# A change to a kernel

A Trainium2 kernel in Tile. Each change is traced through the code before it is run; then its result is given, and at the end why.

## The inputs

From the reference program:

~~~python
D_MODEL = 1024
BATCH = 1
SEQ = 1024
DEPTH = 1
DEC_BATCH = 8
DEC_SEQ = 4
PAST_LEN = 8192
PAGE_SIZE = 128
D_LRU = D_MODEL // 2
LRU_BLOCKS = 8
LRU_BW = D_LRU // LRU_BLOCKS
CONV_W = 4
LRU_C = 8.0
D_RWKV = D_MODEL - D_LRU
RWKV_HEAD = 64
RWKV_HEADS = D_RWKV // RWKV_HEAD
R_DECAY = 64
R_ICLR = 64
R_GATE = 128
D_MIX = D_LRU + D_RWKV
RWKV_PROJ_W = 3 * D_RWKV + R_DECAY + R_ICLR + R_GATE
IN_W = 2 * D_LRU + RWKV_PROJ_W
D_FF = 256 * ((8 * D_MODEL // 3 + 255) // 256)
N_MOD = 9
NORM_EPS = 1e-6
GN_EPS = 64e-5
L2_EPS = 1e-12
kernel_name = "hybrid_rglru_rwkv7_adaln_step"
~~~

The reference program's inputs, by name, type and shape:

~~~text
x_prompt: float32 [1, 1024, 1024]
x_sample: float32 [8, 4, 1024]
c_prompt: float32 [1, 1024]
c_sample: float32 [8, 1024]
state_lru_conv: float32 [1, 8, 3, 512]
state_lru_h: float32 [1, 8, 512]
state_rwkv_shift: float32 [1, 8, 1792]
state_rwkv_wkv: float32 [1, 8, 8, 64, 64]
w_ada: float32 [1, 1024, 9216]
b_ada: float32 [1, 9216]
ffn1_norm: float32 [1, 1024]
ffn1_w_gate: float32 [1, 1024, 2816]
ffn1_w_up: float32 [1, 1024, 2816]
ffn1_w_down: float32 [1, 2816, 1024]
mix_norm: float32 [1, 1024]
w_in: float32 [1, 1024, 2816]
w_out: float32 [1, 1024, 1024]
lru_conv_w: float32 [1, 4, 512]
lru_conv_b: float32 [1, 512]
lru_wx: float32 [1, 8, 64, 64]
lru_bx: float32 [1, 512]
lru_wa: float32 [1, 8, 64, 64]
lru_ba: float32 [1, 512]
lru_lambda: float32 [1, 512]
rwkv_mu: float32 [1, 1792]
rwkv_w0: float32 [1, 512]
rwkv_w2: float32 [1, 64, 512]
rwkv_a0: float32 [1, 512]
rwkv_a2: float32 [1, 64, 512]
rwkv_g2: float32 [1, 128, 512]
rwkv_k_k: float32 [1, 512]
rwkv_k_a: float32 [1, 512]
rwkv_r_k: float32 [1, 8, 64]
rwkv_ln_w: float32 [1, 512]
rwkv_ln_b: float32 [1, 512]
ffn2_norm: float32 [1, 1024]
ffn2_w_gate: float32 [1, 1024, 2816]
ffn2_w_up: float32 [1, 1024, 2816]
ffn2_w_down: float32 [1, 2816, 1024]
final_norm: float32 [1024]
~~~

## The kernel

This version passes the check below. Parts that the changes do not touch are left out, as marked.

~~~python
import numpy as np
from contextlib import ExitStack
import concourse.bass as bass
import concourse.tile as tile
from concourse import mybir
F32 = mybir.dt.float32
F32R = mybir.dt.float32r
AF = mybir.ActivationFunctionType
ALU = mybir.AluOpType
PSUM = bass.MemoryType.PSUM
D, NP, NB, TS = 1024, 1024, 8, 4
T = NP + NB * TS
KD = D // 128
DFF = 2816
NH = DFF // 128
C0 = 352
# ... lines 17 to 23 stand in the diff
L2_EPS = 1e-12
V_N1, V_NM, V_N2, V_NF = 72, 80, 88, 96
V_CW, V_CB, V_BX, V_BA, V_LAM = 104, 120, 124, 128, 132
V_MU, V_W0, V_A0, V_KK, V_KA, V_RK, V_LNW, V_LNB = 136, 150, 154, 158, 162, 166, 170, 174
def trunk(tc, a):
    nc = tc.nc
    es = ExitStack()
    const = es.enter_context(tc.tile_pool(name="const", bufs=1, reuse_waits="tile"))
    W_, PL_, m = {}, {}, {}
    def split(raw, hi, lo):
        nc.scalar.activation(hi, raw, AF.Copy)
        nc.vector.tensor_tensor(lo, raw, hi.bitcast(F32), op=ALU.subtract)
    def weight(src):
        r = W_["r"].tile([128, 1024], F32, tag="wr", name="wr")
        nc.sync.dma_start(r, src)
        h = W_["s"].tile([128, 1024], F32R, tag="wh", name="wh")
        l = W_["s"].tile([128, 1024], F32R, tag="wl", name="wl")
        split(r, h, l)
        return h, l
    def mm3(ps, parts):
        n = len(parts)
        for i, (wh, wl, xh, xl) in enumerate(parts):
            nc.tensor.matmul(ps, wh, xl, start=(i == 0), stop=False)
            nc.tensor.matmul(ps, wl, xh, start=False, stop=False)
            nc.tensor.matmul(ps, wh, xh, start=False, stop=(i == n - 1))
    vec = const.tile([128, 178], F32, name="vec")
    nc.sync.dma_start(vec, a["vec"])
    cT = const.tile([128, KD, 32], F32, name="cT")
    nc.vector.memset(cT, 0.0)
    ctr = const.tile([128, KD, 9], F32, name="ctr")
# ... lines 54 to 62 left out
    hp = es.enter_context(tc.tile_pool(name="hp", bufs=1, reuse_waits="tile"))
    mod = const.tile([128, 72, 9], F32, name="mod")
    E = const.tile([128, 9], F32, name="E")
    nc.vector.tensor_tensor(E, ident[:, 0:9], ident[:, 32:41], op=ALU.add)
    nc.vector.tensor_tensor(E, E, ident[:, 64:73], op=ALU.add)
    nc.vector.tensor_tensor(E, E, ident[:, 96:105], op=ALU.add)
    def ada(b, pp, sp):
        t0, st = (b, KD) if b < KD else (2 * b, 1)
        ps = pp.tile([128, 256], F32, tag="sm", name="adaps")
# ... lines 72 to 79 left out
        r = sp.tile([128, 256], F32, tag="adar", name="adar")
        nc.scalar.activation(r, ps, AF.Copy)
        pt = pp.tile([128, 2, 9], F32, tag="sm", name="adat")
# ... lines 83 to 90 left out
    def rstd_of(ci, pp, sp):
        c, n = CH[ci]
        acc = sp.tile([128, n], F32, tag="t", name="nacc")
        for k in range(KD):
            if k == 0:
                nc.scalar.activation(acc, x[:, 0, c:c + n], AF.Square)
            else:
                sq = sp.tile([128, n], F32, tag="t", name="nsq")
                nc.scalar.activation(sq, x[:, k, c:c + n], AF.Square)
                nc.vector.tensor_tensor(acc, acc, sq, op=ALU.add)
        ps = pp.tile([128, n], F32, tag="sm", name="nps")
        nc.tensor.matmul(ps, ones, acc, start=True, stop=True)
        sd = sp.tile([128, n], F32, tag="t", name="nsd")
        nc.scalar.activation(sd, ps, AF.Sqrt, bias=eps)
        rs = sp.tile([128, n], F32, tag="rs", name="nrs")
        nc.vector.reciprocal(rs, sd)
        return rs
    def norm(k, ci, rs, sc, i_sh, hh, hl, sp):
        c, n = CH[ci]
        np_ = n if ci < 2 else PL
        t = sp.tile([128, n], F32, tag="t", name="nt")
        sh = mod[:, 8 * i_sh + k, :]
        nc.vector.scalar_tensor_tensor(t[:, 0:np_], x[:, k, c:c + np_], sc[:, k, 0:1], rs[:, 0:np_],
                                       op0=ALU.mult, op1=ALU.mult)
        nc.scalar.activation(hh[:, k, c:c + np_], t[:, 0:np_], AF.Identity, bias=sh[:, 0:1])
        nc.vector.scalar_tensor_tensor(hl[:, k, c:c + np_], t[:, 0:np_], sh[:, 0:1],
                                       hh[:, k, c:c + np_].bitcast(F32), op0=ALU.add, op1=ALU.subtract)
        if np_ < n:
            ts = t[:, np_:n]
            tk = ts.rearrange("p (b s) -> p b s", b=NB)
            nc.vector.tensor_tensor(ts, x[:, k, NP:T], rs[:, np_:n], op=ALU.mult)
            nc.vector.tensor_tensor(tk, tk, sc[:, k, 1:9].unsqueeze(2).to_broadcast([128, NB, TS]), op=ALU.mult)
            nc.vector.tensor_tensor(tk, tk, sh[:, 1:9].unsqueeze(2).to_broadcast([128, NB, TS]), op=ALU.add)
            nc.scalar.activation(hh[:, k, NP:T], ts, AF.Copy)
            nc.vector.tensor_tensor(hl[:, k, NP:T], ts, hh[:, k, NP:T].bitcast(F32), op=ALU.subtract)
    def acc_x(ps, ci, ob, g, gs):
        c, n = CH[ci]
        np_ = n if ci < 2 else PL
        nc.vector.scalar_tensor_tensor(x[:, ob, c:c + np_], ps[:, 0:np_], g[:, ob, 0:1], x[:, ob, c:c + np_],
                                       op0=ALU.mult, op1=ALU.add)
        if np_ < n:
            sv = sacc[:, ob, :].rearrange("p (b s) -> p b s", b=NB)
            nc.vector.tensor_tensor(sacc[:, ob, :], ps[:, np_:n], sacc[:, ob, :], op=ALU.add)
    sacc = const.tile([128, KD, 32], F32, name="sacc")
    def add_samples(g):
        for ob in range(KD):
            sv = sacc[:, ob, :].rearrange("p (b s) -> p b s", b=NB)
            nc.vector.tensor_tensor(sv, sv, g[:, ob, 1:9].unsqueeze(2).to_broadcast([128, NB, TS]), op=ALU.mult)
# ... lines 139 to 146 stand in the diff
                next(bg, None)
                wu = weight(a[pre + "_w_up"][m])
                next(bg, None)
                fh = hid.tile([128, T], F32R, tag="fh", name="fh")
                fl = hid.tile([128, T], F32R, tag="fl", name="fl")
                hid_t.append((fh, fl))
                for ci, (c, n) in enumerate(CH):
                    pg = pp.tile([128, n], F32, tag="mm", name="pg")
                    pu = pp.tile([128, n], F32, tag="mm", name="pu")
                    for ps, w in ((pg, wg), (pu, wu)):
                        mm3(ps, [(w[0][:, 128 * k:128 * k + 128], w[1][:, 128 * k:128 * k + 128],
                                  hh[:, k, c:c + n], hl[:, k, c:c + n]) for k in range(KD)])
                    sg = sp.tile([128, n], F32, tag="t", name="sg")
                    nc.scalar.activation(sg, pg, AF.Silu)
                    hf = sp.tile([128, n], F32, tag="t", name="hf")
                    nc.vector.tensor_tensor(hf, pu, sg, op=ALU.mult)
                    split(hf, fh[:, c:c + n], fl[:, c:c + n])
            wd = []
            for m in ms:
                wd.append(weight(a[pre + "_w_down"][m]))
                next(bg, None)
            last = ms[-1] == NH - 1
            jobs = [(ob, ci) for ci in range(3) for ob in range(KD)]
            for ob, ci in jobs:
                c, n = CH[ci]
                ps = pp.tile([128, n], F32, tag="mm", name="pd")
                mm3(ps, [(wd[j][0][:, 128 * ob:128 * ob + 128], wd[j][1][:, 128 * ob:128 * ob + 128],
# ... lines 174 to 180 stand in the diff
    dAR = dram.tile([4, 128, 2, T], F32, name="dar")
    dBV = dram.tile([4, 128, T], F32, name="dbv")
    dT = dram.tile([4, 2, NP, 32], F32, name="dt")
    dTs = [[dram.tile([32 * 32 + 64], F32, name=f"dts{h}{p}") for p in range(2)] for h in range(4)]
    def smp(ap, w=TS):
        return ap.rearrange("p (b s) -> p b s", s=w)
    def chk(ap, w=32):
        return ap.rearrange("p (c s) -> p c s", s=w)
    def mixer_consts():
        m = {}
        w2 = PL_['mc'].tile([128, 512], F32, name="w2a2")
        nc.sync.dma_start(w2, a["w2a2"])
        m["w2"] = w2
        g2 = PL_['mc'].tile([128, 512], F32, name="g2w")
        nc.sync.dma_start(g2, a["g2"])
        m["g2"] = g2
        for n, sh in (("cmask", [128, 64]), ("smask", [32, 64]), ("bmask", [128, NB]), ("shiftT", [128, 14, NB]),
                      ("convT", [128, 4, NB, 3]), ("h0T", [128, 4, NB])):
            m[n] = PL_['mc'].tile(sh, F32, name=n)
            nc.sync.dma_start(m[n], a[n])
        rst = PL_['mc'].tile([128, T], mybir.dt.bfloat16, name="rst")
        nc.vector.memset(rst, 1.0)
        nc.vector.memset(rst[:, 0:NP:32], 0.0)
        nc.vector.memset(rst[:, NP:T:TS], 0.0)
        m["rst"] = rst
        bo = PL_['mc'].tile([128, 128], F32, name="bo")
# ... lines 207 to 210 left out
        hv = PL_['mc'].tile([128, 178], F32, name="hv")
        nc.vector.tensor_scalar(hv, vec, 0.5, None, op0=ALU.mult)
        m["hv"] = hv
        om = PL_['mc'].tile([128, 14], F32, name="om")
        nc.vector.tensor_scalar(om, vec[:, V_MU:V_MU + 14], -1.0, 1.0, op0=ALU.mult, op1=ALU.add)
        m["om"] = om
        oka = PL_['mc'].tile([128, 4], F32, name="oka")
        nc.vector.tensor_scalar(oka, hv[:, V_KA:V_KA + 4], -1.0, 1.0, op0=ALU.mult, op1=ALU.add)
        m["oka"] = oka
        m["shO"] = PL_['mc'].tile([128, 14, 9], F32, name="shO")
        m["cvO"] = PL_['mc'].tile([128, 4, 9, 3], F32, name="cvO")
        m["hO"] = PL_['mc'].tile([128, 4, 9], F32, name="hO")
        m["pc"] = PL_['mc'].tile([128, NC, 4], F32, name="pc")
        m["pcs"] = PL_['mc'].tile([128, 4, NB], F32, name="pcs")
        e2 = PL_['mc'].tile([128, 1], F32, name="gneps")
# ... lines 226 to 228 left out
        t = [PL_['mc'].tile([128, 4], F32, name=f"spt{i}") for i in range(5)]
# ... lines 230 to 248 left out
            w = PL_['mc'].tile([128, 4, 128], F32, name=n)
# ... lines 250 to 257 left out
        for ci, (c, n) in enumerate(CH):
            ps = P.tile([128, n], F32, tag="mm", name="pj")
# ... lines 260 to 276 left out
        for ci, c, n, ps in proj(wi):
# ... lines 278 to 285 left out
    def rwkv_prep(hp_, wa):
# ... lines 287 to 289 left out
        for ci, (c, n) in enumerate(CH):
# ... lines 291 to 306 left out
        nc.vector.tensor_copy(m["pcs"][:, hp_, :].unsqueeze(2), Ps[:, :, 4:5])
# ... lines 308 to 310 left out
        rn = PL_['sm_'].tile([128, 9, 2], F32, tag="rn", name="rn")
# ... lines 312 to 331 left out
        AR = ARt()
# ... lines 333 to 345 left out
        for s0 in (0, 4, 8):
            ns, nch = (4, 4) if s0 < 8 else (1, 1)
            n = 32 * nch
            for par in range(2):
                pg = P.tile([128, 8, 64], F32, tag="q", name="pgm")
                for s in range(ns):
                    for kb, src in ((0, kt), (1, bt)):
                        for c in range(nch):
                            t0 = 128 * (s0 + s) + 32 * c
# ... lines 355 to 357 left out
                gm = PL_['sm_'].tile([128, 8, 64], F32, tag="gm", name="gm")
# ... lines 359 to 366 left out
        rk = PL_['sm_'].tile([128, 128], F32, tag="rk", name="rk")
        nc.vector.tensor_scalar(rk, m["bo"], col(vec, V_RK), None, op0=ALU.mult)
        v_ = shifted(8 + hp_, 16 + hp_)
        bv = S("bv")
        for ci, (c, n) in enumerate(CH):
# ... lines 372 to 375 left out
        for s in range(9):
            n = 128 if s < 8 else 32
            pt = P.tile([128, 3, 128], F32, tag="q", name="ptr")
            for j, src in enumerate((kt, bt, v_)):
                nc.tensor.transpose(pt[0:n, j, :], src[:, 128 * s:128 * s + n], ident)
            kb = PL_['sm_'].tile([128, 2, 3, 64], F32, tag="kbv", name="kbv")
            nc.scalar.activation(kb[0:n].rearrange("p a j v -> p j a v"), pt[0:n].rearrange("p j (a v) -> p j a v", a=2), AF.Copy)
            nc.sync.dma_start(dKBV[hp_, 128 * s:128 * s + n], kb[0:n].rearrange("p a j v -> p a (j v)"))
    def inverse(b):
        M = S("Mt", 1024).rearrange("p (s t) -> p s t", t=32)
        Tt = S("Tt", 1024)
        tmp = S("tm", 1024)
        T3 = Tt.rearrange("p (s t) -> p s t", t=32)
        for h2 in range(2):
            for par in range(2):
                q = 32 * (2 * h2 + par)
                nc.sync.dma_start(M[q:q + 32], dG[2 * b + h2, par].rearrange("(c s) f -> c s f", s=32)[:, :, 64:96])
        nc.vector.memset(Tt, 0.0)
        nc.vector.memset(Tt[:, 0:1024:33], 1.0)
        for t in range(1, 32):
            tv = tmp[:, 0:t * t].rearrange("p (i j) -> p i j", j=t)
            nc.vector.tensor_tensor(tv, T3[:, 0:t, 0:t], M[:, 0:t, t].unsqueeze(1).to_broadcast([128, t, t]), op=ALU.mult)
            nc.vector.tensor_reduce(T3[:, 0:t, t:t + 1], tv, axis=mybir.AxisListType.X, op=ALU.add)
        for h2 in range(2):
            for par in range(2):
                q = 32 * (2 * h2 + par)
                nc.sync.dma_start(dT[2 * b + h2, par].rearrange("(c s) t -> c s t", s=32), T3[q:q + 32])
    def diag4(flat, off, pitch):
        w = 4 * pitch + 4
        return flat[off:off + NB * w].rearrange("(b x) -> b x", x=w)[:, 0:4 * pitch].rearrange("b (s y) -> b s y", y=pitch)[:, :, 0:4]
    def inverse_s():
        z = PL_['sm_'].tile([32, 32], F32, tag="zs", name="zs")
        nc.vector.memset(z, 0.0)
        M = PL_['sm_'].tile([64, 4, 4], F32, tag="Ms", name="Ms")
        Tt = PL_['sm_'].tile([64, 4, 4], F32, tag="Tts", name="Tts")
        tmp = PL_['sm_'].tile([64, 4, 4], F32, tag="tms", name="tms")
        for h in range(4):
            for par in range(2):
                q = 16 * h + 8 * par
                nc.sync.dma_start(dTs[h][par][0:1024].rearrange("(s f) -> s f", f=32), z)
                nc.sync.dma_start(M[q:q + 8], diag4(dGs[h][par], 64, 128))
        nc.vector.memset(Tt, 0.0)
        nc.vector.memset(Tt.rearrange("p s t -> p (s t)")[:, 0:16:5], 1.0)
        for t in range(1, 4):
            tv = tmp[:, 0:t, 0:t]
            nc.vector.tensor_tensor(tv, Tt[:, 0:t, 0:t], M[:, 0:t, t].unsqueeze(1).to_broadcast([64, t, t]), op=ALU.mult)
            nc.vector.tensor_reduce(Tt[:, 0:t, t:t + 1], tv, axis=mybir.AxisListType.X, op=ALU.add)
        for h in range(4):
            for par in range(2):
                q = 16 * h + 8 * par
                nc.sync.dma_start(diag4(dTs[h][par], 0, 32), Tt[q:q + 8])
    QS = [(q, q // 2, q % 2, slice(32 * q, 32 * q + 32)) for q in range(4)]
    def vterm(ps, gm, kb, stop):
        for g2 in range(2):
            for q, par, g1, qs in QS:
                nc.tensor.matmul(ps[qs, g2, :], gm[qs, g2, 0:32], kb[qs, g2, 128:192], start=(g2 == 0), stop=stop and g2 == 1,
                                 tile_position=(32 * q, 32 * q))
    def sterm(ps, ar, j, St, t0, stop):
        for g2 in range(2):
            for q, par, g1, qs in QS:
                v = slice(64 * par, 64 * par + 64)
                nc.tensor.matmul(ps[qs, g2, :], ar[v, 2 * g2 + g1, j, t0:t0 + 32], St[v, 2 * g2 + g1, :],
                                 start=False, stop=stop and g2 == 1, tile_position=(64 * par, 32 * q))
    def uterm(ps, tt, W):
        for g2 in range(2):
            for q, par, g1, qs in QS:
                nc.tensor.matmul(ps[qs, g2, :], tt[qs, g2, :], W[qs, g2, :], start=True, stop=True, tile_position=(32 * q, 32 * q))
    def yterm(ps, gm, kb, U, j, start, stop):
        for g2 in range(2):
            for q, par, g1, qs in QS:
# ... lines 446 to 452 stand in the diff
            kbt = PL_['rg'].tile([128, 4, 2, 192], F32, tag="ckb", name="ckb")
            gmt = PL_['rg'].tile([128, 4, 2, 128], F32, tag="cgm", name="cgm")
            ttt = PL_['rg'].tile([128, 4, 2, 32], F32, tag="ctt", name="ctt")
            for g in range(4):
                nc.sync.dma_start(ar[:, g], dAR[g, :, :, 128 * s:128 * s + 128])
            for q, par, g1, qs in QS:
                for c in range(4):
                    t0 = 128 * s + 32 * c
# ... lines 461 to 487 stand in the diff
                yterm(py[:, c], gm, kb, U, 0, c == 0, False)
                sterm(py[:, c], ar, 1, St, 32 * c, False)
                yterm(py[:, c], gm, kb, U, 1, False, c == 3)
# ... lines 491 to 497 stand in the diff
        nc.vector.tensor_reduce(mu[:, 0:nh].unsqueeze(2), py, axis=mybir.AxisListType.X, op=ALU.add)
        nc.vector.tensor_scalar(mu[:, 0:nh], mu[:, 0:nh], 1.0 / 64, None, op0=ALU.mult)
        yc = PL_['gn_'].tile([128, 8, 64], F32, tag="yc", name="yc")
        nc.vector.tensor_tensor(yc[:, 0:nh], py, mu[:, 0:nh].unsqueeze(2).to_broadcast([128, nh, 64]), op=ALU.subtract)
        sq = PL_['gn_'].tile([128, 8, 64], F32, tag="ysq", name="ysq")
        nc.scalar.activation(sq[:, 0:nh], yc[:, 0:nh], AF.Square)
        va = PL_['sm_'].tile([128, 8], F32, tag="gva", name="gva")
        nc.vector.tensor_reduce(va[:, 0:nh].unsqueeze(2), sq[:, 0:nh], axis=mybir.AxisListType.X, op=ALU.add)
        nc.scalar.activation(va[:, 0:nh], va[:, 0:nh], AF.Sqrt, scale=1.0 / 64, bias=m["gneps"])
        nc.vector.reciprocal(va[:, 0:nh], va[:, 0:nh])
        nc.vector.tensor_tensor(yc[:, 0:nh], yc[:, 0:nh], va[:, 0:nh].unsqueeze(2).to_broadcast([128, nh, 64]), op=ALU.mult)
        pt = P.tile([128, nch, 4, 32], F32, tag="q", name="ptY")
        for c in range(nch):
            nc.tensor.transpose(pt[:, c, :, :].rearrange("p a b -> p (a b)"), yc[:, 2 * c:2 * c + 2, :].rearrange("p a b -> p (a b)"), ident)
        bv = PL_['gn_'].tile([128, 4, 128], F32, tag="bvl", name="bvl")
# ... lines 513 to 533 stand in the diff
            for g2 in range(2):
                g = 2 * g2 + g1
                nc.sync.dma_start(kb[qs, g2], dKBV[g, NP:T, par])
                nc.sync.dma_start(gm[qs, g2], dGs[g][par][0:4096].rearrange("(s f) -> s f", f=128))
                nc.sync.dma_start(tt[qs, g2], dTs[g][par][0:1024].rearrange("(s f) -> s f", f=32))
        bm = m["bmask"].unsqueeze(2).to_broadcast([128, NB, 64])
        def from_state(j, ps_small):
            out = PL_['rs_'].tile([128, 2, 64], F32, tag="sW", name="sW")
            nc.vector.tensor_copy(out, ps_small)
            for g2 in range(2):
                ps = P.tile([128, NB, 64], F32, tag="q", name="psS")
# ... lines 545 to 574 stand in the diff
            for l in range(2):
                g = 2 * g2 + l
                ps = P.tile([128, NB, 64], F32, tag="q", name="psN")
                for j in range(2):
                    for q, par, g1, qs in QS:
                        if g1 == l:
# ... lines 581 to 589 stand in the diff
        Rs = smp(R[:, 3 + NP:3 + NP + 56], 7)
        nc.vector.memset(R[:, 0:3], 0.0)
        nc.vector.tensor_copy(Rs[:, :, 0:3], m["convT"][:, f])
        for ci, c, n, ps in proj(f):
            evac_pad(R, 3, ps, ci, c, n)
        nc.vector.tensor_copy(m["cvO"][:, f, 0, :], R[:, NP:NP + 3])
        nc.vector.tensor_copy(m["cvO"][:, f, 1:9, :], Rs[:, :, 4:7])
        xc = S("xc")
        for j in (3, 0, 1, 2):
            w = vec[:, V_CW + 4 * j + f:V_CW + 4 * j + f + 1]
            for out, src in ((xc[:, 0:NP], R[:, j:j + NP]), (smp(xc[:, NP:T]), Rs[:, :, j:j + 4])):
                if j == 3:
                    nc.scalar.activation(out, src, AF.Identity, scale=w, bias=col(V_CB))
                else:
                    nc.vector.scalar_tensor_tensor(out, src, w, out, op0=ALU.mult, op1=ALU.add)
        gx, ga = S("gx"), S("ga")
        for ci, (c, n) in enumerate(CH):
            for w, dst, vb in ((m["wg"][0], gx, V_BX), (m["wg"][1], ga, V_BA)):
                ps = P.tile([128, n], F32, tag="q", name="pgl")
                nc.tensor.matmul(ps, w[:, f, :], xc[:, c:c + n], start=True, stop=True)
                nc.scalar.activation(dst[:, c:c + n], ps, AF.Sigmoid, bias=col(vb))
        th = S("th")
        nc.scalar.activation(th, ga, AF.Tanh, scale=m["sp4"][:, f:f + 1])
        nc.scalar.activation(ga, ga, AF.Exp, scale=m["nsp8"][:, f:f + 1])
        nc.scalar.activation(th, th, AF.Sqrt)
        nc.vector.scalar_tensor_tensor(th, ga, 1.0, th, op0=ALU.add, op1=ALU.mult)
        nc.vector.tensor_tensor(gx, gx, xc, op=ALU.mult)
        nc.vector.tensor_tensor(gx, gx, th, op=ALU.mult)
        a0, b0 = smp(ga[:, NP:T])[:, :, 0:1], smp(gx[:, NP:T])[:, :, 0:1]
        t = PL_['sm_'].tile([128, NB, 1], F32, tag="lt", name="lt")
        nc.vector.tensor_tensor(t, a0, m["h0T"][:, f].unsqueeze(2), op=ALU.mult)
        nc.vector.tensor_tensor(b0, b0, t, op=ALU.add)
        nc.vector.memset(a0, 0.0)
        h = S("h")
        nc.vector.tensor_tensor_scan(h, ga, gx, 0.0, ALU.mult, ALU.add)
        nc.vector.tensor_copy(m["hO"][:, f, 0:1], h[:, NP - 1:NP])
        nc.vector.tensor_copy(m["hO"][:, f, 1:9].unsqueeze(2), smp(h[:, NP:T])[:, :, 3:4])
        ge = S("xc")
        for ci, c, n, ps in proj(4 + f):
            nc.scalar.activation(ge[:, c:c + n], ps, AF.Gelu_apprx_tanh)
        y = S("y")
        nc.vector.tensor_tensor(y, h, ge, op=ALU.mult)
        return y
    def w_out(half):
        for og in range(2):
            W = []
            for kp in range(2):
                r = W_['r'].tile([128, 2, 512], F32, tag="wr", name="wor")
                k0 = 4 * half + 2 * kp
                nc.sync.dma_start(r, a["w_out"][k0:k0 + 2].rearrange("k p o -> p k o")[:, :, 512 * og:512 * og + 512])
                hi = W_['s'].tile([128, 2, 512], F32R, tag="wh", name="woh")
                lo = W_['s'].tile([128, 2, 512], F32R, tag="wl", name="wol")
                split(r, hi, lo)
                W += [(hi[:, j], lo[:, j], k0 + j) for j in range(2)]
            for ci, (c, n) in enumerate(CH):
# ... lines 645 to 651 stand in the diff
        def __init__(self, pool, bufs):
            self.pool, self.bufs = pool, bufs
        def tile(self, shape, dt, tag, name):
            return self.pool.tile(shape, dt, tag=tag, name=name, bufs=self.bufs[tag])
    def opened(ph, name, bufs, **kw):
        return Pool(ph.enter_context(tc.tile_pool(name=name, bufs=1, **kw, reuse_waits="tile")), bufs)
    def h_tiles(n):
        return (hp.tile([128, KD, T], F32R, tag="hh", name="hh" + n), hp.tile([128, KD, T], F32R, tag="hl", name="hl" + n))
    xT = a["xT"].rearrange("(k p) t -> p k t", p=128)
    sc1 = const.tile([128, KD, 9], F32, name="sc1")
    sc2 = const.tile([128, KD, 9], F32, name="sc2")
    sc3 = const.tile([128, KD, 9], F32, name="sc3")
    g1c = const.tile([128, KD, 9], F32, name="g1c")
    g3c = const.tile([128, KD, 9], F32, name="g3c")
# ... lines 666 to 675 stand in the diff
        x = xp.tile([128, KD, T], F32, tag="x", name="x")
        P = opened(ph, "pp", {"mm": 6, "sm": 2}, space=PSUM)
        hid, sp = ffn_pools(ph)
        for (c, n) in CH:
            nc.sync.dma_start(x[:, :, c:c + n], xT[:, :, c:c + n])
        hh, hl = h_tiles("1")
        rs = [rstd_of(ci, P, sp) for ci in range(3)]
        for k in range(KD):
            for _ in ada(k, P, sp):
                pass
            coeff(sc1, 1, k, V_N1)
            for ci in range(3):
                norm(k, ci, rs[ci], sc1, 0, hh, hl, sp)
        def rest():
            for b in range(KD, 36):
                yield from ada(b, P, sp)
                if b == 11:
                    nc.scalar.activation(g1c, mod[:, 16:24, :], AF.Copy, scale=0.5)
        bg = rest()
        ffn("ffn1", hh, hl, g1c, P, sp, hid, bg=bg)
        for _ in bg:
            pass
        for k in range(KD):
            coeff(sc2, 4, k, V_NM)
# ... lines 700 to 717 stand in the diff
                return sl.tile([128, n], F32, "s", name)
            def ARt():
                return sl.tile([128, 2, T], F32, "AR", "AR")
            xw = shifted(12, 20)
            wa = sl.tile([128, T], F32, "wa", "wa")
            nc.scalar.activation(wa[0:64], xw[0:64], AF.Tanh)
# ... lines 724 to 765 stand in the diff
        for ci in range(3):
            r = rstd_of(ci, P, sp)
            for k in range(KD):
                norm(k, ci, r, sc3, 6, hh, hl, sp)
        ffn("ffn2", hh, hl, g3c, P, sp, hid)
        yT = a["yT"].rearrange("(k p) t -> p k t", p=128)
        for ci, (c, n) in enumerate(CH):
            r = rstd_of(ci, P, sp)
            for k in range(KD):
# ... lines 775 to 780 stand in the diff
    L = {}
    xt = np.concatenate([f("x_prompt").reshape(NP, D), f("x_sample").reshape(NB * TS, D)], 0)
    L["xT"] = xt.T
    c = np.concatenate([f("c_prompt"), f("c_sample")], 0)
    L["cT"] = c.T.reshape(KD, 128, 9).transpose(1, 0, 2)
    w = f("w_ada")[0].reshape(2, 4, 128, 72, 128)
    order = [t for j in range(KD) for t in (j, KD + j)] + list(range(2 * KD, 72))
    L["w_ada"] = w[:, :, :, order].reshape(2, 4, 128, 36, 256).transpose(3, 0, 2, 1, 4)
    for p in ("ffn1", "ffn2"):
        for n in ("gate", "up"):
            L[f"{p}_w_{n}"] = f(f"{p}_w_{n}")[0].reshape(KD, 128, NH, 128).transpose(2, 1, 0, 3).reshape(NH, 128, 1024)
        L[f"{p}_w_down"] = f(f"{p}_w_down")[0].reshape(NH, 128, D)
    L["w_in"] = f("w_in")[0].reshape(KD, 128, 22, 128).transpose(2, 1, 0, 3).reshape(22, 128, 1024)
    perm = np.concatenate([64 * (2 * (2 * g2 + j % 2) + j // 2) + np.arange(64) for j in range(4) for g2 in range(2)])
    L["w_out"] = f("w_out")[0][np.concatenate([np.arange(512), 512 + perm])].reshape(KD, 128, D)
# ... lines 796 to 798 left out
    L["vec"] = np.concatenate(vs, 0).T
    L["w2a2"] = np.concatenate([f("rwkv_w2")[0], f("rwkv_a2")[0]], 0)
    L["g2"] = f("rwkv_g2")[0][:, perm]
    L["lru_wx"], L["lru_wa"] = f("lru_wx")[0], f("lru_wa")[0]
    L["shiftT"] = f("state_rwkv_shift")[0].reshape(NB, 14, 128).transpose(2, 1, 0)
    L["convT"] = f("state_lru_conv")[0].reshape(NB, 3, 4, 128).transpose(3, 2, 0, 1)
    L["h0T"] = f("state_lru_h")[0].reshape(NB, 4, 128).transpose(2, 1, 0)
    L["wkvT"] = f("state_rwkv_wkv")[0].reshape(NB, 4, 2, 64, 64).transpose(2, 4, 1, 0, 3).reshape(128, 4, NB, 64)
# ... lines 807 to 809 left out
    L["bmask"] = (p // TS == np.arange(NB)[None, :]).astype(np.float32)
    return {k: np.ascontiguousarray(v) for k, v in L.items()}
_OUTS = {"yT": (D, T), "p_wkv": (128, 4, 64), "s_wkv": (128, 4, NB, 64), "shO": (128, 14, 9), "cvO": (128, 4, 9, 3), "hO": (128, 4, 9)}
def kernel(**inputs):
# ... lines 814 to 828 left out
    pw = g("p_wkv").reshape(2, 64, 4, 64).transpose(2, 0, 3, 1).reshape(1, 1, 8, 64, 64)
# ... lines 830 to 836 left out
~~~

## The check

Each version is built for the chip and then run in the instruction-level simulator with its race detector on. The run must end, and the outputs must be finite and agree with the reference within bounds. A version can fail by a data race, a semaphore race, a deadlock, NaN or inf, wrong values, a read of memory that it has not written, or a refusal by the build. The simulator fills memory that was never written with NaN and refuses most reads of bytes that still belong to an earlier tile. Tile gives a tile its slot at its first write; tiles of one tag take their slots in the order in which the code first writes them, while other ready work may be reordered; a deadlock over slots is found when the kernel is built.

## Change 1, to the kernel above

~~~diff
--- before.py
+++ after.py
@@ -17,7 +17,7 @@
 CH = [(0, 352), (352, 352), (704, 352)]
 PL = NP - 704
 NORM_EPS = 1e-6
-GRP = 3
+GROUPS = [(g, g + 3) for g in range(0, 18, 3)] + [(18, 22)]
 DL = 0.6065306597126334
 NC = NP // 32
 GN_EPS = 64e-5
@@ -139,8 +139,8 @@
         nc.vector.tensor_tensor(x[:, :, NP:T], x[:, :, NP:T], sacc, op=ALU.add)
     def ffn(pre, hh, hl, gc, pp, sp, hid, bg=iter(())):
         nc.vector.memset(sacc, 0.0)
-        for g0 in range(0, NH, GRP):
-            ms = list(range(g0, min(NH, g0 + GRP)))
+        for g0, g1 in GROUPS:
+            ms = list(range(g0, g1))
             hid_t = []
             for m in ms:
                 wg = weight(a[pre + "_w_gate"][m])
@@ -174,7 +174,7 @@
                           hid_t[j][0][:, c:c + n], hid_t[j][1][:, c:c + n]) for j in range(len(ms))])
                 acc_x(ps, ci, ob, gc, None)
         add_samples(gc)
-    dram = es.enter_context(tc.tile_pool(name="dram", bufs=1, space=bass.MemoryType.DRAM, reuse_waits="tile"))
+    dram = es.enter_context(tc.tile_pool(name="dram", bufs=1, space=bass.MemoryType.DRAM))
     dKBV = dram.tile([4, T, 2, 192], F32, name="dkbv")
     dG = dram.tile([4, 2, NP, 128], F32, name="dg")
     dGs = [[dram.tile([32 * 128 + 256], F32, name=f"dgs{h}{p}") for p in range(2)] for h in range(4)]
@@ -446,7 +446,7 @@
                 nc.tensor.matmul(ps[qs, g2, :], gm[qs, g2, 32 + 64 * j:64 + 64 * j], kb[qs, g2, 128:192] if j == 0 else U[qs, g2, :],
                                  start=start and g2 == 0, stop=stop and g2 == 1, tile_position=(32 * q, 32 * q))
     def chain():
-        St = PL_['stp'].tile([128, 4, 64], F32, tag="S", name="S0", bufs=3)
+        St = PL_['stp'].tile([128, 4, 64], F32, tag="S", name="S0")
         nc.vector.memset(St, 0.0)
         for s in range(8):
             ar = PL_['rg'].tile([128, 4, 2, 128], F32, tag="car", name="car")
@@ -461,27 +461,27 @@
                     nc.sync.dma_start(kbt[qs, c], dKBV[g1:4:2, t0:t0 + 32, par].rearrange("g p f -> p g f"))
                     nc.sync.dma_start(gmt[qs, c], dG[g1:4:2, par, t0:t0 + 32].rearrange("g p f -> p g f"))
                     nc.sync.dma_start(ttt[qs, c], dT[g1:4:2, par, t0:t0 + 32].rearrange("g p f -> p g f"))
-            py = P.tile([128, 4, 2, 64], F32, tag="q", name="py")
+            py = P.tile([128, 4, 2, 64], F32, tag="py", name="py")
             for c in range(4):
                 kb, gm, tt = kbt[:, c], gmt[:, c], ttt[:, c]
-                pw = P.tile([128, 2, 64], F32, tag="q", name="pw")
+                pw = P.tile([128, 2, 64], F32, tag="wu", name="pw")
                 vterm(pw, gm, kb, False)
                 sterm(pw, ar, 0, St, 32 * c, True)
                 W = PL_['stp'].tile([128, 2, 64], F32, tag="W", name="W")
                 nc.scalar.activation(W, pw, AF.Copy)
-                pu = P.tile([128, 2, 64], F32, tag="q", name="pu")
+                pu = P.tile([128, 2, 64], F32, tag="wu", name="pu")
                 uterm(pu, tt, W)
                 U = PL_['stp'].tile([128, 2, 64], F32, tag="U", name="U")
                 nc.vector.tensor_copy(U, pu)
                 pd = P.tile([128, 2, 512], F32, tag="pd", name="pd")
                 for j in range(2):
                     for g2 in range(2):
-                        for q, par, g1, qs in QS:
+                        for q, par, g1, qs in QS[0], QS[2], QS[1], QS[3]:
                             v = slice(64 * par, 64 * par + 64)
                             nc.tensor.matmul(pd[v, g1, 64 * g2:64 * g2 + 64], kb[qs, g2, 64 * j:64 * j + 64],
                                              kb[qs, g2, 128:192] if j == 0 else U[qs, g2, :],
                                              start=(j == 0 and g2 == 0), stop=(j == 1 and g2 == 1), tile_position=(32 * q, 64 * par))
-                Sn = PL_['stp'].tile([128, 4, 64], F32, tag="S", name="Sn", bufs=3)
+                Sn = PL_['stp'].tile([128, 4, 64], F32, tag="S", name="Sn")
                 nc.vector.tensor_tensor(Sn.rearrange("p (h l) v -> p l h v", l=2), pd[:, :, 0:128].rearrange("p l (h v) -> p l h v", h=2),
                                         St.rearrange("p (h l) v -> p l h v", l=2), op=ALU.add)
                 nc.vector.tensor_tensor(Sn, Sn, m["pc"][:, 4 * s + c, :].unsqueeze(2).to_broadcast([128, 4, 64]), op=ALU.mult)
@@ -491,7 +491,7 @@
                 St = Sn
             post(py.rearrange("p c a v -> p (c a) v"), 128 * s, 4)
         nc.sync.dma_start(a["p_wkv"], St)
-    def post(py, t0, nch):
+    def post(py, t0, nch, late=None):
         nh = 2 * nch
         w = 32 * nch
         mu = PL_['sm_'].tile([128, 8], F32, tag="gmu", name="gmu")
@@ -513,21 +513,27 @@
         for g2 in range(2):
             for j in range(4):
                 nc.sync.dma_start(bv[64 * g2:64 * g2 + 64, j, 0:w], dBV[2 * g2 + j % 2, 64 * (j // 2):64 * (j // 2) + 64, t0:t0 + w])
+        o1 = PL_['gn_'].tile([128, 4, w], F32, tag="o1" if late is None else "so", name="o1")
         for g in range(4):
-            o1 = PL_['gn_'].tile([128, 128], F32, tag="o1", name="o1")
-            nc.vector.scalar_tensor_tensor(chk(o1[:, 0:w]), pt[:, :, g, :], vec[:, V_LNW + g:V_LNW + g + 1], chk(bv[:, g, 0:w]),
+            nc.vector.scalar_tensor_tensor(chk(o1[:, g]), pt[:, :, g, :], vec[:, V_LNW + g:V_LNW + g + 1], chk(bv[:, g, 0:w]),
                                            op0=ALU.mult, op1=ALU.add)
-            pg = P.tile([128, w], F32, tag="q", name="pgt")
-            nc.tensor.matmul(pg, m["g2"][:, 128 * g:128 * g + 128], m["sgd"][:, t0:t0 + w], start=True, stop=True)
-            nc.vector.scalar_tensor_tensor(o1[:, 0:w], o1[:, 0:w], vec[:, V_LNB + g:V_LNB + g + 1], pg, op0=ALU.add, op1=ALU.mult)
-            split(o1[:, 0:w], yh[:, 4 + g, t0:t0 + w], yl[:, 4 + g, t0:t0 + w])
-    def sample_rwkv():
+        pg = P.tile([128, 4, w], F32, tag="q", name="pgt")
+        for g in range(4):
+            nc.tensor.matmul(pg[:, g], m["g2"][:, 128 * g:128 * g + 128], m["sgd"][:, t0:t0 + w], start=True, stop=True)
+        for g in range(4):
+            nc.vector.scalar_tensor_tensor(o1[:, g], o1[:, g], vec[:, V_LNB + g:V_LNB + g + 1], pg[:, g], op0=ALU.add, op1=ALU.mult)
+        if late is not None:
+            late.append(o1)
+        else:
+            split(o1, m["yh"][:, 4:8, t0:t0 + w], m["yl"][:, 4:8, t0:t0 + w])
+    def sample_rwkv(late):
         ar = PL_['rs_'].tile([128, 4, 2, 32], F32, tag="sar", name="sar")
         kb = PL_['rs_'].tile([128, 2, 192], F32, tag="skb", name="skb")
         gm = PL_['rs_'].tile([128, 2, 128], F32, tag="sgm", name="sgm")
         tt = PL_['rs_'].tile([128, 2, 32], F32, tag="stt", name="stt")
-        S0 = PL_['rs_'].tile([128, 4, NB, 64], F32, tag="sS", name="sS")
-        nc.sync.dma_start(S0, a["wkvT"])
+        S0 = [S("sS", 1024).rearrange("p (g b v) -> p g b v", g=2, b=NB) for _ in range(2)]
+        for i in range(2):
+            nc.sync.dma_start(S0[i], a["wkvT"][:, 2 * i:2 * i + 2])
         for g in range(4):
             nc.sync.dma_start(ar[:, g], dAR[g, :, :, NP:T])
         for q, par, g1, qs in QS:
@@ -545,30 +551,31 @@
                 for q, par, g1, qs in QS:
                     v = slice(64 * par, 64 * par + 64)
                     nc.tensor.matmul(ps[qs].rearrange("p b v -> p (b v)"), ar[v, 2 * g2 + g1, j, :],
-                                     S0[v, 2 * g2 + g1].rearrange("p b v -> p (b v)"),
+                                     S0[g2][v, g1].rearrange("p b v -> p (b v)"),
                                      start=True, stop=True, tile_position=(64 * par, 32 * q))
-                t = PL_['rs_'].tile([128, NB, 64], F32, tag="sx", name="sx")
+                t = S("sx", 512).rearrange("p (b v) -> p b v", b=NB)
                 nc.vector.tensor_tensor(t, ps, bm, op=ALU.mult)
                 t2 = PL_['rs_'].tile([128, 64], F32, tag="sx2", name="sx2")
                 nc.vector.tensor_reduce(t2.unsqueeze(2), t.rearrange("p b v -> p v b"), axis=mybir.AxisListType.X, op=ALU.add)
                 nc.vector.tensor_tensor(out[:, g2], out[:, g2], t2, op=ALU.add)
             return out
-        pw = P.tile([128, 2, 64], F32, tag="q", name="pws")
+        pw = P.tile([128, 2, 64], F32, tag="wu", name="pws")
         vterm(pw, gm, kb, True)
         W = from_state(0, pw)
-        pu = P.tile([128, 2, 64], F32, tag="q", name="pus")
+        pu = P.tile([128, 2, 64], F32, tag="wu", name="pus")
         uterm(pu, tt, W)
         U = PL_['rs_'].tile([128, 2, 64], F32, tag="sU", name="sU")
         nc.vector.tensor_copy(U, pu)
-        py = P.tile([128, 2, 64], F32, tag="q", name="pys")
+        py = P.tile([128, 2, 64], F32, tag="wu", name="pys")
         yterm(py, gm, kb, U, 0, True, False)
         yterm(py, gm, kb, U, 1, False, True)
         Y = from_state(1, py)
-        post(Y, NP, 1)
+        post(Y, NP, 1, late)
         for g2 in range(2):
             ex = []
+            es_ = S("se", 1024).rearrange("p (j b v) -> p j b v", j=2, b=NB)
             for j in range(2):
-                e = PL_['rs_'].tile([128, NB, 64], F32, tag=f"se{j}", name="se")
+                e = es_[:, j]
                 src = kb[:, g2, 128:192] if j == 0 else U[:, g2]
                 nc.vector.tensor_tensor(e, src.unsqueeze(1).to_broadcast([128, NB, 64]), bm, op=ALU.mult)
                 ex.append(e)
@@ -581,9 +588,9 @@
                             nc.tensor.matmul(ps[64 * par:64 * par + 64].rearrange("p b v -> p (b v)"), kb[qs, g2, 64 * j:64 * j + 64],
                                              ex[j][qs].rearrange("p b v -> p (b v)"), start=(j == 0), stop=(j == 1),
                                              tile_position=(32 * q, 64 * par))
-                nc.vector.tensor_tensor(S0[:, g], ps, S0[:, g], op=ALU.add)
-                nc.vector.tensor_tensor(S0[:, g], S0[:, g], m["pcs"][:, g, :].unsqueeze(2).to_broadcast([128, NB, 64]), op=ALU.mult)
-        nc.sync.dma_start(a["s_wkv"], S0)
+                nc.vector.tensor_tensor(S0[g2][:, l], ps, S0[g2][:, l], op=ALU.add)
+                nc.vector.tensor_tensor(S0[g2][:, l], S0[g2][:, l], m["pcs"][:, g, :].unsqueeze(2).to_broadcast([128, NB, 64]), op=ALU.mult)
+            nc.sync.dma_start(a["s_wkv"][:, 2 * g2:2 * g2 + 2], S0[g2])
     def lru(f):
         col = lambda i: vec[:, i + f:i + f + 1]
         R = S("R", 3 + NP + 56)
@@ -645,7 +652,7 @@
                 for o4 in range(4):
                     ob = 4 * og + o4
                     ps = P.tile([128, n], F32, tag="mm", name="po")
-                    mm3(ps, [(h_[:, 128 * o4:128 * o4 + 128], l_[:, 128 * o4:128 * o4 + 128], yh[:, k, c:c + n], yl[:, k, c:c + n])
+                    mm3(ps, [(h_[:, 128 * o4:128 * o4 + 128], l_[:, 128 * o4:128 * o4 + 128], m["yh"][:, k, c:c + n], m["yl"][:, k, c:c + n])
                              for h_, l_, k in W])
                     acc_x(ps, ci, ob, g2c, None)
     class Pool:
@@ -666,10 +673,10 @@
     g2c = mod[:, 40:48, :]
     dX = dram.tile([128, KD, T], F32, name="dx")
     def ffn_pools(ph):
-        W_["r"] = ph.enter_context(tc.tile_pool(name="wraw", bufs=4, reuse_waits="tile"))
-        W_["s"] = ph.enter_context(tc.tile_pool(name="wspl", bufs=5, reuse_waits="tile"))
-        hid = ph.enter_context(tc.tile_pool(name="hid", bufs=4, reuse_waits="tile"))
-        sp = opened(ph, "sp", {"t": 4, "rs": 3, "adar": 1})
+        W_["r"] = ph.enter_context(tc.tile_pool(name="wraw", bufs=4, side="right", reuse_waits="tile"))
+        W_["s"] = ph.enter_context(tc.tile_pool(name="wspl", bufs=5, side="right", reuse_waits="tile"))
+        hid = ph.enter_context(tc.tile_pool(name="hid", bufs=4, side="right", reuse_waits="tile"))
+        sp = opened(ph, "sp", {"t": 4, "rs": 3, "adar": 1}, side="right")
         return hid, sp
     with ExitStack() as ph:
         xp = ph.enter_context(tc.tile_pool(name="xp", bufs=1, reuse_waits="tile"))
@@ -700,18 +707,20 @@
             coeff(sc3, 7, k, V_N2)
         nc.scalar.activation(g3c, mod[:, 64:72, :], AF.Copy, scale=0.5)
         hh, hl = h_tiles("2")
-        for ci in range(3):
+        for ci, (c, n) in enumerate(CH):
             r = rstd_of(ci, P, sp)
             for k in range(KD):
                 norm(k, ci, r, sc2, 3, hh, hl, sp)
-        nc.sync.dma_start(dX, x)
+            nc.sync.dma_start(dX[:, :, c:c + n], x[:, :, c:c + n])
+    late = []
+    xst = ExitStack()
     with ExitStack() as mx:
-        PL_["mc"] = mx.enter_context(tc.tile_pool(name="mc", bufs=1, reuse_waits="tile"))
-        P = opened(mx, "ppm", {"mm": 2, "q": 4, "pd": 1}, space=PSUM)
-        m.update(mixer_consts())
-        W_["r"] = mx.enter_context(tc.tile_pool(name="wrawm", bufs=3, reuse_waits="tile"))
-        W_["s"] = mx.enter_context(tc.tile_pool(name="wsplm", bufs=3, reuse_waits="tile"))
+        PL_["mc"] = mx.enter_context(tc.tile_pool(name="mc", bufs=1, side="right", reuse_waits="tile"))
+        W_["r"] = mx.enter_context(tc.tile_pool(name="wrawm", bufs=2, side="right", reuse_waits="tile"))
+        W_["s"] = mx.enter_context(tc.tile_pool(name="wsplm", bufs=3, side="right", reuse_waits="tile"))
         with ExitStack() as ph:
+            P = opened(ph, "ppm", {"mm": 3, "q": 5}, space=PSUM)
+            m.update(mixer_consts())
             sl = opened(ph, "sl", {"s": 13, "AR": 1, "wa": 1})
             PL_["sm_"] = ph.enter_context(tc.tile_pool(name="sm", bufs=2, reuse_waits="tile"))
             def S(name, n=T):
@@ -724,42 +733,41 @@
             nc.scalar.activation(wa[64:128], xw[64:128], AF.Copy)
             for h in range(4):
                 rwkv_prep(h, wa)
-                if h % 2:
-                    inverse(h // 2)
-            inverse_s()
             xg = shifted(13, 21)
             sgd = PL_["mc"].tile([128, T], F32, tag="sgd", name="sgd")
             nc.scalar.activation(sgd, xg, AF.Tanh, scale=0.5)
             nc.vector.tensor_scalar(sgd, sgd, 0.5, 0.5, op0=ALU.mult, op1=ALU.add)
             m["sgd"] = sgd
-            ys = [lru(f) for f in range(4)]
-            yh, yl = h_tiles("y")
-            for f in range(4):
-                split(ys[f], yh[:, f], yl[:, f])
-        with ExitStack() as ph:
-            xp = ph.enter_context(tc.tile_pool(name="xp2", bufs=1, reuse_waits="tile"))
-            x = xp.tile([128, KD, T], F32, tag="x", name="x2")
+            inverse_s()
+            for b in range(2):
+                inverse(b)
+        with ExitStack() as p2:
+            P = opened(p2, "ppc", {"mm": 2, "wu": 2, "pd": 1, "py": 1, "q": 1}, space=PSUM)
+            PL_["sm_"] = p2.enter_context(tc.tile_pool(name="sm2", bufs=2, side="right", reuse_waits="tile"))
+            PL_["stp"] = opened(p2, "stp", {"S": 3, "W": 2, "U": 2}, side="right")
+            PL_["gn_"] = opened(p2, "gn", {"yc": 1, "ysq": 1, "bvl": 1, "o1": 1, "so": 1}, side="right")
+            PL_["rs_"] = p2.enter_context(tc.tile_pool(name="rsm", bufs=1, side="right", reuse_waits="tile"))
+            PL_["rg"] = p2.enter_context(tc.tile_pool(name="rg", bufs=2, side="right", reuse_waits="tile"))
+            with ExitStack() as ph:
+                sl = opened(ph, "sl2", {"s": 8})
+                ys = [lru(f) for f in range(4)]
+                m["yh"], m["yl"] = h_tiles("y")
+                for f in range(4):
+                    split(ys[f], m["yh"][:, f], m["yl"][:, f])
+                sample_rwkv(late)
+                with tc.high_priority(3000):
+                    chain()
+            x = xst.enter_context(tc.tile_pool(name="xp2", bufs=1, reuse_waits="tile")).tile([128, KD, T], F32, tag="x", name="x2")
             nc.sync.dma_start(x, dX)
             nc.vector.memset(sacc, 0.0)
-            with ExitStack() as p2:
-                PL_["sm_"] = p2.enter_context(tc.tile_pool(name="sm2", bufs=2, reuse_waits="tile"))
-                PL_["stp"] = p2.enter_context(tc.tile_pool(name="stp", bufs=2, reuse_waits="tile"))
-                PL_["gn_"] = opened(p2, "gn", {"yc": 2, "ysq": 1, "bvl": 1, "o1": 2})
-                with tc.tile_pool(name="rg", bufs=2, reuse_waits="tile") as PL_["rg"]:
-                    chain()
-                with tc.tile_pool(name="rsm", bufs=1, reuse_waits="tile") as PL_["rs_"]:
-                    sample_rwkv()
-                w_out(0)
-                w_out(1)
-                add_samples(g2c)
+            split(late[0], m["yh"][:, 4:8, NP:T], m["yl"][:, 4:8, NP:T])
+            w_out(0)
+            w_out(1)
+            add_samples(g2c)
             nc.sync.dma_start(a["shO"], m["shO"])
             nc.sync.dma_start(a["cvO"], m["cvO"])
             nc.sync.dma_start(a["hO"], m["hO"])
-            nc.sync.dma_start(dX, x)
     with ExitStack() as ph:
-        xp = ph.enter_context(tc.tile_pool(name="xp3", bufs=1, reuse_waits="tile"))
-        x = xp.tile([128, KD, T], F32, tag="x", name="x3")
-        nc.sync.dma_start(x, dX)
         P = opened(ph, "pp3", {"mm": 6, "sm": 2}, space=PSUM)
         hid, sp = ffn_pools(ph)
         hh, hl = h_tiles("3")
@@ -775,6 +783,7 @@
                 t = sp.tile([128, n], F32, tag="t", name="yo")
                 nc.vector.scalar_tensor_tensor(t, x[:, k, c:c + n], vec[:, V_NF + k:V_NF + k + 1], r, op0=ALU.mult, op1=ALU.mult)
                 nc.sync.dma_start(yT[:, k, c:c + n], t)
+    xst.close()
     es.close()
 def layout(i):
     f = lambda n: np.asarray(i[n])
~~~

### Trace

1. Hunks in order.
 - GRP=3 becomes GROUPS: six triples up to 18, then (18,22).
 - The ffn loop uses GROUPS; tags wr, wh, wl, fh, fl.
 - The DRAM pool loses `reuse_waits`.
 - chain: S loses its per-call bufs; py gets tag "py", pw/pu tag "wu"; the pd matmuls run in order QS 0,2,1,3.
 - post: one o1 [128,4,w], one pg [128,4,w], optional `late`.
 - sample_rwkv: S0 becomes two tiles of tag "s"; sx and se also come from S; the s_wkv store is split.
 - w_out reads `m["yh"]`, `m["yl"]`.
 - ffn pools go to side right; dX is stored by chunk.
 - Mixer: PSUM pools ppm and ppc; lru, sample and chain move under p2 with sl2 of 8 slots; x2 lives on in xst; the second dX round trip goes.

2. GROUPS: 0-3, 3-6, ..., 15-18, 18-22 cover all 22 blocks once. In the last trip `ms=[18,19,20,21]`, so four fh and four fl are live against `bufs=4`. Their predecessors (15..17) are freed by down matmuls that stand earlier in the PE queue. For wd, four pairs are needed of 5. With wg and wu of block 21 still live, the fourth wd waits for block 21's matmuls, which need no wd. `next(bg)` still runs three times per block. No cycle.

3. Does the pd order collide? QS entries are (q, par=q//2, g1=q%2). Writes go to `pd[v, g1, ...]`: QS[0] to partitions 0-63 of bank 0, QS[2] to 64-127 of bank 0, QS[1] to 0-63 of bank 1, QS[3] to 64-127 of bank 1. Consecutive row tiles 0 and 64 share bank 0. The Trainium skill's PSUM page quotes a vendor warning about row tiles in one bank, but its measured error is for one bank and one quadrant; these quadrants differ, and each bank-and-half pair always comes from a single q. Flags: `start=(j == 0 and g2 == 0)` comes once per pair, before its other three writes, and touches only its own quadrants. Columns 0-127, which Sn reads, are all written. This closes on the quadrants.

4. PSUM totals. ppm: 3+5 = 8 banks. ppc: mm 2, wu 2, pd one tile of 4096 B = 2 banks, py 1, q 1 = 8. Both pools fit exactly, and ppm is closed with ph before ppc opens.

5. Single q slot in ppc. In post, pt is written by the transposes and read by the four first STTs into o1; those reads all come before pg's first write in the code, so pg takes the slot after them. pg is 4*128*4 = 2048 B, one bank. Four matmuls with start=True clear bits over the bank but leave the data, and none accumulates, so all four quarters read right. Each STT has one PSUM tensor input: pt in the first, pg in the second. For w=32, `chk(o1[:, g])` is [128,1,32], matching `pt[:, :, g, :]`.

6. wu with two slots: pws is released by the copy at the head of from_state, pus by the copy to U, and pys takes a freed slot. In chain, pw and pu alternate, each evacuated before the next step needs it. py has one slot: py of s=1 waits for the reduce and subtract in post of s=0, which need nothing from s=1. S has 3 slots, with two live at a time. W and U have two as before. No wait closes a ring.

7. Does `tc.high_priority(3000)` turn shared tags around? The tags q, wu, gmu, gva, yc, ysq and bvl are written first by sample and then by chain. First writes keep code order, so chain waits for sample there; sample never waits for chain, and its late result sits in tag "so", while chain's uses "o1". The late split after chain reads "so", which nobody else claims. Ring not found.

8. Tag "s" with 8 slots in sl2. One lru makes R, xc, gx, ga, th, h, xc, y: eight tiles. Must four y's survive? With rotation by index, y1 would want y0's slot; but the passing code with 13 slots also held y0 past 13 further tiles, and the language gives slots from a free pool. For f=3, three y's are live; the peak inside is xc, gx, ga, th = 4, total 7. At the end h, ge, y make 3+3 = 6. Afterwards the splits free the y's, and sample holds two sS plus sx, or two sS plus se tiles. It fits.

9. hh for "y" has one slot in hp. Its first write, `split(ys[0], ...)`, waits for the last proj of lru(3), which is before it and does not need yh. All eight blocks are written: 0-3 by these splits, 4-7 columns 0..1023 by eight posts of 128, 1024..1055 by `split(late[0], ...)`. w_out follows. Every byte it reads has a writer.

10. S0 indexing: `a["wkvT"][:, 2*i:2*i+2]` is [128,2,8,64] = 1024 per partition; `S0[g2][v, g1]` replaces index 2*g2+g1, `S0[g2][:, l]` replaces g=2*g2+l. The store stands after the l loop. se: 1024 = 2*8*64, e = `es_[:, j]`. Shapes agree.

11. Names: S is a closure over `sl`, rebound to sl2 before lru runs; P is rebound likewise; `m["sgd"]` is set in the first phase; `m` in w_out and post is the trunk's dict. x is bound to x2 before w_out and stays for ffn2, with xst closed before es. On the left side the order is const, hp, then sl2 closed, then xp2: a proper stack. PL_["gn_"] is still open at the late split.

12. DRAM: dX is stored in three chunks of 352 = 1056 columns, then loaded whole; Tile tracks the tile's writers. The inverses run after all rwkv_prep calls, before chain reads dT. dTs keeps zero-then-diagonal order.

13. Space in p2, bytes per partition, rounded to 32. mc visible: about 19328. wrawm 8192, wsplm 24576, stp 5120, gn 8704, rsm 5120, rg 2*15360 = 30720, sm2 about 192, sl2 8*4352 = 34816 (R is 1083*4 = 4332). Sum 136768. hp is 67584. Visible const with ident, ones and eps assumed: about 8224. Total about 212576 against about 212,800: some 200 B left. Const and mc lines left out cannot be counted, so this does not close firmly. The ffn phase: 102016 + 33792 + 67584 + 8224 = 211616, unchanged by this diff. With xp2 (33792) in place of sl2, p2 shrinks.

14. Weighing. No certain fault came up. The thin place is the byte total of step 13, which would give a refusal by the build; after it, slot order under the raised priority. The riskiest new access is the late split from "so", closed by gn_ being open and that tag having one user. The forecast is a pass, with space the main doubt.

Verdict before the run: it passes the check (chance of passing: 73 in 100).

### Result

The version passed the check.

## Why change 1 passed

A near version deadlocked:

~~~text
DeadlockException: Deadlock detected!
Tile bvl_12245 (needed by I-12246, InstDMACopy from kernel.py::515) is waiting for a slot of tag 'bvl' (without tag= or offset=, a tile's tag is its name) of pool 'gn' (bufs=1); all of that tag's slots are held by bvl_11838.
Tile pgt_11849 (needed by I-11850, InstMatmult from kernel.py::521) is waiting for a slot of tag 'q' of pool 'ppc' (bufs=1); all of that tag's slots are held by ptY_11833.
Tile o1_11861 (needed by I-11862, InstTensorScalarPtr from kernel.py::518) is waiting for a slot of tag 'o1' (without tag= or offset=, a tile's tag is its name) of pool 'gn' (bufs=2); all of that tag's slots are held by o1_11847, o1_11854.
[cut]
~~~

From that version to this one (the hunks that bear on the fault; one other is left out):

~~~diff
--- before.py
+++ after.py
@@ -514,15 +514,17 @@
             for j in range(4):
                 nc.sync.dma_start(bv[64 * g2:64 * g2 + 64, j, 0:w], dBV[2 * g2 + j % 2, 64 * (j // 2):64 * (j // 2) + 64, t0:t0 + w])
+        o1 = PL_['gn_'].tile([128, 4, w], F32, tag="o1" if late is None else "so", name="o1")
         for g in range(4):
-            o1 = PL_['gn_'].tile([128, w], F32, tag="o1" if late is None else f"so{g}", name="o1")
-            nc.vector.scalar_tensor_tensor(chk(o1[:, 0:w]), pt[:, :, g, :], vec[:, V_LNW + g:V_LNW + g + 1], chk(bv[:, g, 0:w]),
+            nc.vector.scalar_tensor_tensor(chk(o1[:, g]), pt[:, :, g, :], vec[:, V_LNW + g:V_LNW + g + 1], chk(bv[:, g, 0:w]),
                                            op0=ALU.mult, op1=ALU.add)
-            pg = P.tile([128, w], F32, tag="q", name="pgt")
-            nc.tensor.matmul(pg, m["g2"][:, 128 * g:128 * g + 128], m["sgd"][:, t0:t0 + w], start=True, stop=True)
-            nc.vector.scalar_tensor_tensor(o1[:, 0:w], o1[:, 0:w], vec[:, V_LNB + g:V_LNB + g + 1], pg, op0=ALU.add, op1=ALU.mult)
-            if late is not None:
-                late.append(o1)
-            else:
-                split(o1[:, 0:w], m["yh"][:, 4 + g, t0:t0 + w], m["yl"][:, 4 + g, t0:t0 + w])
+        pg = P.tile([128, 4, w], F32, tag="q", name="pgt")
+        for g in range(4):
+            nc.tensor.matmul(pg[:, g], m["g2"][:, 128 * g:128 * g + 128], m["sgd"][:, t0:t0 + w], start=True, stop=True)
+        for g in range(4):
+            nc.vector.scalar_tensor_tensor(o1[:, g], o1[:, g], vec[:, V_LNB + g:V_LNB + g + 1], pg[:, g], op0=ALU.add, op1=ALU.mult)
+        if late is not None:
+            late.append(o1)
+        else:
+            split(o1, m["yh"][:, 4:8, t0:t0 + w], m["yl"][:, 4:8, t0:t0 + w])
     def sample_rwkv(late):
         ar = PL_['rs_'].tile([128, 4, 2, 32], F32, tag="sar", name="sar")
@@ -744,5 +746,5 @@
             PL_["sm_"] = p2.enter_context(tc.tile_pool(name="sm2", bufs=2, side="right", reuse_waits="tile"))
             PL_["stp"] = opened(p2, "stp", {"S": 3, "W": 2, "U": 2}, side="right")
-            PL_["gn_"] = opened(p2, "gn", {"yc": 1, "ysq": 1, "bvl": 1, "o1": 2, "so0": 1, "so1": 1, "so2": 1, "so3": 1}, side="right")
+            PL_["gn_"] = opened(p2, "gn", {"yc": 1, "ysq": 1, "bvl": 1, "o1": 1, "so": 1}, side="right")
             PL_["rs_"] = p2.enter_context(tc.tile_pool(name="rsm", bufs=1, side="right", reuse_waits="tile"))
             PL_["rg"] = p2.enter_context(tc.tile_pool(name="rg", bufs=2, side="right", reuse_waits="tile"))
~~~

The weak place is `post`, whose `ptY` and `pgt` share tag `q`, one slot in `ppc`. The new code runs all four first reads of `pt` into one `o1` before `pg` is first written, so `ptY` can be released; then one `pg` of 4 * 128 * 4 = 2048 bytes, one bank, serves the four matmuls. Each has `start=True`; the PSUM page says that clears bits, not data, so the earlier quarters stay.

The near version made `o1` and `pg` inside the loop over g. Its message gives the ring. `pgt_11849` waits for `q`, held by `ptY_11833`, which still has reads to come in later trips. The third trip's `o1_11861` waits for tag `o1`, two slots, held by `o1_11847` and `o1_11854`. Those are freed only after the multiply by `pg` and the split, which need `pgt`. `bvl_12245`, most likely the next chain block's, is behind it: `bvl_11838` still has reads pending.

The rule comes from the message: a tile waits until its tag's slot is released. The earlier passing kernel had the same loop with two `o1` slots, but `"q": 4` left slots beside `ptY`. The sample call had a separate tag per g, so the `o1` part of the ring is the chain's.

The trace in hindsight. The forecast was right. Step 5 decided it: it saw the single `q` slot and closed it by "those reads all come before pg's first write in the code". It did not name the other half, the `o1` slots; one `o1` tile holding all four groups removes that. Step 6 walked `wu`, `py`, `S`, `W` and `U` in code order, and step 7 the tags that the sample and the chain share; no step walked the single `pd` slot.

The recount agrees: 8 banks in each PSUM pool, eight tiles per `lru`, and about 212,600 bytes against about 212,800.

Step 13 rested on left-out const and mc lines, with ident, ones and eps assumed; the build settles that it fits. The pass also settles the slot order of step 7 under raised priority. Step 3's row tiles sharing a bank stay unproven on the chip: not run there.

To carry over. When a PSUM tag is cut to one slot, check in each loop whether a second tile of that tag is first written while the first still has reads to come, and whether those reads wait on slots that only the second tile's result frees.
